# A change to a kernel

A Trainium2 kernel in Tile. Each change is traced through the code before it is run; then its result is given, and at the end why.

## The reference

~~~python
import jax, jax.numpy as jnp
from jax import lax
import numpy as np
D_MODEL = 1024
BATCH = 1
SEQ = 1024
DEPTH = 1
D_MIX = 2 * D_MODEL
CONV_W = D_MIX // 4
CONV_K = 31
RET_W = D_MIX // 4
RET_HEADS = 4
RET_HD = RET_W // RET_HEADS
RET_CHUNK = 128
MLA_W = D_MIX // 2
MLA_HEADS = 8
MLA_V_HD = MLA_W // MLA_HEADS
MLA_NOPE = 128
MLA_ROPE = 64
MLA_Q_RANK = 384
MLA_KV_RANK = 256
ATTN_BLOCK = 128
ROPE_BASE = 10000.0
EPS = 1e-6
OFF_RET = 2 * CONV_W
OFF_QLAT = OFF_RET + 3 * RET_W
OFF_KVLAT = OFF_QLAT + MLA_Q_RANK
OFF_KROPE = OFF_KVLAT + MLA_KV_RANK
OFF_GATE = OFF_KROPE + MLA_ROPE
N_IN = OFF_GATE + D_MIX
SPLIT_POINTS = (OFF_RET, OFF_QLAT, OFF_KVLAT, OFF_KROPE, OFF_GATE)
kernel_name = "hybrid_conv_retention_mla_encoder"
def rmsnorm(x, g):
    xf = x.astype(jnp.float32)
    y = xf * lax.rsqrt(jnp.mean(xf * xf, axis=-1, keepdims=True) + EPS)
    return (y * g.astype(jnp.float32)).astype(x.dtype)
def rope_tables(seq, dim, dtype):
    inv = 1.0 / (ROPE_BASE ** (jnp.arange(0, dim, 2, dtype=jnp.float32) / dim))
    ang = jnp.arange(seq, dtype=jnp.float32)[:, None] * inv[None, :]
    ang = jnp.concatenate([ang, ang], axis=-1)
    return jnp.cos(ang).astype(dtype), jnp.sin(ang).astype(dtype)
def apply_rope(x, cos, sin):
    x1, x2 = jnp.split(x, 2, axis=-1)
    return x * cos + jnp.concatenate([-x2, x1], axis=-1) * sin
def conv_module(u, dw_w, dw_b, ln_g, ln_b):
    a, b = jnp.split(u, 2, axis=-1)
    h = a * jax.nn.sigmoid(b)
    h = lax.conv_general_dilated(
        h, dw_w[:, None, :].astype(h.dtype), window_strides=(1,),
        padding=[(CONV_K // 2, CONV_K // 2)],
        dimension_numbers=('NWC', 'WIO', 'NWC'),
        feature_group_count=CONV_W) + dw_b.astype(h.dtype)
    hf = h.astype(jnp.float32)
    mu = jnp.mean(hf, axis=-1, keepdims=True)
    var = jnp.mean(jnp.square(hf - mu), axis=-1, keepdims=True)
    hn = (hf - mu) * lax.rsqrt(var + EPS) * ln_g.astype(jnp.float32) + ln_b.astype(jnp.float32)
    return jax.nn.silu(hn).astype(u.dtype)
def retention_scan(q, k, v, log_g, strict):
    B, H, S, D = q.shape
    C = RET_CHUNK
    N = S // C
    qc = q.reshape(B, H, N, C, D)
    kc = k.reshape(B, H, N, C, D)
    vc = v.reshape(B, H, N, C, D)
    idx = jnp.arange(C, dtype=jnp.float32)
    diff = idx[:, None] - idx[None, :]
    mask = (diff > 0) if strict else (diff >= 0)
    decay_in = jnp.where(mask[None], jnp.exp(log_g[:, None, None] * jnp.maximum(diff, 0.0)[None]), 0.0)
    s = jnp.einsum('bhnid,bhnjd->bhnij', qc, kc) * decay_in[None, :, None]
    inner = jnp.einsum('bhnij,bhnjd->bhnid', s, vc)
    k_dec = jnp.exp(log_g[:, None] * (C - 1 - idx)[None, :])
    kv = jnp.einsum('bhnjd,bhnje->nbhde', kc * k_dec[None, :, None, :, None], vc)
    chunk_dec = jnp.exp(log_g * C)[None, :, None, None]
    def step(state, kv_n):
        return chunk_dec * state + kv_n, state
    _, prev = lax.scan(step, jnp.zeros((B, H, D, D), q.dtype), kv)
    q_dec = jnp.exp(log_g[:, None] * (idx + 1.0)[None, :])
    cross = jnp.einsum('bhnid,nbhde->bhnie', qc * q_dec[None, :, None, :, None], prev)
    return (inner + cross).reshape(B, H, S, D)
def retention_branch(u_qkv, decay_logit, cos, sin):
    B, S, _ = u_qkv.shape
    q, k, v = jnp.split(u_qkv, 3, axis=-1)
    q = q.reshape(B, S, RET_HEADS, RET_HD)
    k = k.reshape(B, S, RET_HEADS, RET_HD)
    v = v.reshape(B, S, RET_HEADS, RET_HD)
    q = apply_rope(q, cos[:, None, :], sin[:, None, :])
    k = apply_rope(k, cos[:, None, :], sin[:, None, :]) * (RET_HD ** -0.5)
    q, k, v = [t.transpose(0, 2, 1, 3).astype(jnp.float32) for t in (q, k, v)]
    log_g = jax.nn.log_sigmoid(decay_logit.astype(jnp.float32))
    flip = lambda t: jnp.flip(t, axis=2)
    o = retention_scan(q, k, v, log_g[0], False) + flip(
        retention_scan(flip(q), flip(k), flip(v), log_g[1], True))
    mu = jnp.mean(o, axis=-1, keepdims=True)
    var = jnp.mean(jnp.square(o - mu), axis=-1, keepdims=True)
    o = (o - mu) * lax.rsqrt(var + EPS)
    return o.transpose(0, 2, 1, 3).reshape(B, S, RET_W).astype(u_qkv.dtype)
def mla_branch(q_lat, kv_lat, k_rope_raw, qa_g, w_uq, kva_g, w_ukv, cos, sin):
    B, S, _ = q_lat.shape
    q = (rmsnorm(q_lat, qa_g) @ w_uq).reshape(B, S, MLA_HEADS, MLA_NOPE + MLA_ROPE)
    q_nope = q[..., :MLA_NOPE]
    q_rope = apply_rope(q[..., MLA_NOPE:], cos[:, None, :], sin[:, None, :])
    kv = (rmsnorm(kv_lat, kva_g) @ w_ukv).reshape(B, S, MLA_HEADS, MLA_NOPE + MLA_V_HD)
    k_nope = kv[..., :MLA_NOPE]
    v = kv[..., MLA_NOPE:]
    k_rope = apply_rope(k_rope_raw, cos, sin)
    scale = (MLA_NOPE + MLA_ROPE) ** -0.5
    nb = S // ATTN_BLOCK
    def to_blocks(t):
        return t.reshape(B, nb, ATTN_BLOCK, *t.shape[2:]).swapaxes(0, 1)
    def attend(blk):
        qn, qr = blk
        s = (jnp.einsum('bqhd,bkhd->bhqk', qn, k_nope)
             + jnp.einsum('bqhr,bkr->bhqk', qr, k_rope))
        p = jax.nn.softmax(s.astype(jnp.float32) * scale, axis=-1).astype(v.dtype)
        return jnp.einsum('bhqk,bkhd->bqhd', p, v)
    o = lax.map(attend, (to_blocks(q_nope), to_blocks(q_rope)))
    return o.swapaxes(0, 1).reshape(B, S, MLA_W)
def setup_inputs(seed: int = 0) -> dict:
    key = jax.random.key(seed)
    ks = jax.random.split(key, 16)
    f32 = jnp.float32
    nrm = lambda k, shape, s: jax.random.normal(k, shape, f32) * s
    base_logit = jnp.log(2.0 ** (5.0 + jnp.arange(RET_HEADS, dtype=f32)) - 1.0)
    return {
        "x": nrm(ks[0], (BATCH, SEQ, D_MODEL), 1.0),
        "norm_g": 1.0 + nrm(ks[1], (DEPTH, D_MODEL), 0.02),
        "w_in": nrm(ks[2], (DEPTH, D_MODEL, N_IN), D_MODEL ** -0.5),
        "conv_dw_w": nrm(ks[3], (DEPTH, CONV_K, CONV_W), CONV_K ** -0.5),
        "conv_dw_b": nrm(ks[4], (DEPTH, CONV_W), 0.02),
        "conv_ln_g": 1.0 + nrm(ks[5], (DEPTH, CONV_W), 0.02),
        "conv_ln_b": nrm(ks[6], (DEPTH, CONV_W), 0.02),
        "ret_decay_logit": base_logit[None, None, :] + nrm(ks[7], (DEPTH, 2, RET_HEADS), 0.1),
        "mla_qa_g": 1.0 + nrm(ks[8], (DEPTH, MLA_Q_RANK), 0.02),
        "mla_w_uq": nrm(ks[9], (DEPTH, MLA_Q_RANK, MLA_HEADS * (MLA_NOPE + MLA_ROPE)), MLA_Q_RANK ** -0.5),
        "mla_kva_g": 1.0 + nrm(ks[10], (DEPTH, MLA_KV_RANK), 0.02),
        "mla_w_ukv": nrm(ks[11], (DEPTH, MLA_KV_RANK, MLA_HEADS * (MLA_NOPE + MLA_V_HD)), MLA_KV_RANK ** -0.5),
        "w_out": nrm(ks[12], (DEPTH, D_MIX, D_MODEL), D_MIX ** -0.5),
        "final_g": 1.0 + nrm(ks[13], (D_MODEL,), 0.02),
    }
def reference(x, norm_g, w_in, conv_dw_w, conv_dw_b, conv_ln_g, conv_ln_b, ret_decay_logit,
              mla_qa_g, mla_w_uq, mla_kva_g, mla_w_ukv, w_out, final_g):
    S = x.shape[1]
    cos_r, sin_r = rope_tables(S, RET_HD, x.dtype)
    cos_m, sin_m = rope_tables(S, MLA_ROPE, x.dtype)
    for l in range(DEPTH):
        h = rmsnorm(x, norm_g[l])
        u = h @ w_in[l]
        u_conv, u_ret, u_q, u_kv, u_kr, u_gate = jnp.split(u, SPLIT_POINTS, axis=-1)
        y_conv = conv_module(u_conv, conv_dw_w[l], conv_dw_b[l], conv_ln_g[l], conv_ln_b[l])
        y_ret = retention_branch(u_ret, ret_decay_logit[l], cos_r, sin_r)
        y_mla = mla_branch(u_q, u_kv, u_kr, mla_qa_g[l], mla_w_uq[l], mla_kva_g[l], mla_w_ukv[l], cos_m, sin_m)
        y = jnp.concatenate([y_conv, y_ret, y_mla], axis=-1) * jax.nn.silu(u_gate)
        x = x + y @ w_out[l]
    return rmsnorm(x, final_g)
_drawn_inputs = setup_inputs
def setup_inputs(seed=0):
    import zlib
    import numpy as np
    out = dict(_drawn_inputs(seed))
    spreads = {}
    factors = {'norm_g': 4.117,
     'conv_dw_b': 8.0,
     'conv_ln_g': 8.0,
     'conv_ln_b': 8.0,
     'mla_qa_g': 8.0,
     'mla_kva_g': 8.0,
     'final_g': 2.739}
    for name, (base, spread) in spreads.items():
        noise = np.random.default_rng([zlib.crc32(name.encode()), seed]).standard_normal(out[name].shape)
        drawn = base * np.exp(spread * noise) if base else spread * noise
        out[name] = __import__('jax').numpy.asarray(drawn.astype(out[name].dtype))
    for name, factor in factors.items():
        out[name] = (out[name] * factor).astype(out[name].dtype)
    return out
~~~

## The kernel

This version passes the check below. Parts that the changes do not touch are left out, as marked.

~~~python
from contextlib import ExitStack
import numpy as np
import concourse.bass as bass
import concourse.tile as tile
from concourse import bass_isa, mybir
F32 = mybir.dt.float32
F32R = mybir.dt.float32r
AF = mybir.ActivationFunctionType
ALU = mybir.AluOpType
AX = mybir.AxisListType
ADD, SUB, MUL, MAX = ALU.add, ALU.subtract, ALU.mult, ALU.max
P = 128
S = 1024
D = 1024
KT = D // P
HS = 512
CONV_K = 31
HALO = CONV_K // 2
NC_CONV = 4
RH = 4
C = 128
NCH = S // C
MH = 8
QT = 3
KVT = 2
NG = 16
EPS = 1e-6
KSCALE = 128.0 ** -0.5
SM_SCALE = 192.0 ** -0.5
UW = 256
NU = 21
VH_BUFS = 10
K_BUFS, Q_BUFS = 4, 2
P_BUFS, PT_BUFS = 3, 2
NWA = 5
NYA = 5
LTB = 3
PRO = ["up", "pp", "pp", "pv", "S", "S"]
MAIN2 = ["pp", "pp"]
BG2 = ["qk", "up", "qk", "up", "qk", "pv"]
T18, T19 = 8, 8
XN = [4, 1, 1, 1, 1, 1, 1, 1]
LASTC = [(0, 0, 256), (1, 0, HS), (0, 256, HS)]
W2_BUFS = 11
NWARM = 12
V_G, V_CW, V_CB, V_LG, V_LB, V_QG, V_KG = 0, 8, 132, 136, 140, 144, 147
NV = 149
def body(tc, xT, x, w_in, w_uqn, w_uqr, w_uk, w_uv, w_out, vecs, decay, final_g,
         t_ret, t_mla, t_idx, t_iota, idm, out):
    nc = tc.nc
    act, dve, pool, pe, sp = nc.scalar, nc.vector, nc.gpsimd, nc.tensor, nc.sync
    def stt(eng, o, a, s, b, op0, op1):
        eng.scalar_tensor_tensor(o, a, s, b, op0=op0, op1=op1)
    def tt(eng, o, a, b, op):
        eng.tensor_tensor(o, a, b, op=op)
    def split_l(eng, lo, src, hi, scale=1.0):
        stt(eng, lo, src, scale, hi.bitcast(F32), MUL, SUB)
    root = ExitStack()
    const = root.enter_context(tc.tile_pool(name="const", bufs=1, side="left"))
    psx = ExitStack()
    psp = [psx.enter_context(tc.tile_pool(name="psum", bufs=1, space=bass.MemoryType.PSUM))]
    PSB = {"qk": 3, "pp": 2, "pv": 1, "up": 2}
    cnt = [0]
    def ps(tag, w=HS):
        cnt[0] += 1
        return psp[0].tile([P, w], F32, name=f"ps{cnt[0]}", tag=tag, bufs=PSB[tag])
    MAIN = ["qk", "pp", "qk", "pp", "qk"]
    BG = ["up", "up", "pv"]
    rr = {"m": 0, "b": 0}
    def ps_main():
        rr["m"] += 1
        return ps(MAIN[rr["m"] % len(MAIN)])
    def ps_bg():
        rr["b"] += 1
        return ps(BG[rr["b"] % len(BG)])
    def mk(pl, shape, dt=F32, tag=None, bufs=None):
        cnt[0] += 1
        kw = {} if bufs is None else {"bufs": bufs}
        return pl.tile(shape, dt, name=f"{tag}{cnt[0]}", tag=tag, **kw)
    r_dram = tc.dram_tile([S], F32, name="r_dram")
    g_dram = [tc.dram_tile([P, S], F32, name=f"g_dram{i}") for i in range(NG)]
    y_dram = [tc.dram_tile([P, S], F32, name=f"y_dram{i}") for i in range(NG)]
    l_dram = [tc.dram_tile([P, S], F32, name=f"l_dram{i}") for i in range(QT + KVT + 1)]
    vec = mk(const, [P, 160], tag="vec")[:, :NV]
    rcol = mk(const, [P, KT], tag="rcol")
    eps_c = mk(const, [P, 8], tag="epsc")
    pool.memset(eps_c, -0.5)
    cwh = mk(const, [P, 144], tag="cwh")[:, :NC_CONV * CONV_K]
    ones = mk(const, [P, P], tag="ones")
    pool.memset(ones, 1.0)
    def rsqrt_col(o, a, scale, eps):
        pool.tensor_scalar(o, a, scale, eps, op0=MUL, op1=ADD)
        n = o.shape[-1]
        pool.tensor_tensor(o, o, eps_c[:, :n], op=ALU.pow)
    p1x = ExitStack()
    p1 = p1x.enter_context(tc.tile_pool(name="p1", bufs=1, side="left"))
    xH = [mk(p1, [P, S], F32R, tag=f"xH{k}") for k in range(KT)]
    xL = [mk(p1, [P, S], F32R, tag=f"xL{k}") for k in range(KT)]
    rbc = mk(p1, [P, S], tag="rbc")
    edge = mk(root.enter_context(tc.tile_pool(name="edge", bufs=1, side="right")), [P, 24], tag="edge")
    pool.memset(edge, 0.0)
    r0x = ExitStack()
    r0 = r0x.enter_context(tc.tile_pool(name="r0", bufs=1, side="right"))
    cvx = ExitStack()
    cv = cvx.enter_context(tc.tile_pool(name="cv", bufs=1, side="right"))
    ssx = mk(cv, [P, S], tag="cm")
    def load_x(k, n):
        tf = mk(cv, [P, S + 2 * HALO], tag="hp", bufs=4)[:, :S] if k < 4 else mk(cv, [P, S], tag="acc", bufs=4)
        g = vec[:, V_G + k:V_G + k + 1]
        for i in range(n):
            c = slice(i * S // n, (i + 1) * S // n)
            sp.dma_start(tf[:, c], xT[k * P:(k + 1) * P, c])
            if k == 0 and i == 0:
                pool.dma_start(vec, vecs)
                w0[0][2](0, 1)
            act.activation(xH[k][:, c], tf[:, c], AF.Identity, scale=g)
            split_l(dve, xL[k][:, c], tf[:, c], xH[k][:, c], g)
        xraw.append(tf)
    def sq_x(k):
        tf = xraw[k]
        if k == 0:
            act.activation(ssx, tf, AF.Square)
        else:
            act.activation(tf, tf, AF.Square)
            tt(dve, ssx, ssx, tf, ADD)
    xraw = []
    def load_w(u, g, steps=()):
        hi = mk(p1, [P, 4, UW], F32R, tag="wh", bufs=4)
        lo = mk(p1, [P, 4, UW], F32R, tag="wl", bufs=4)
        t = mk(p1, [P, 4, UW], tag="wraw", bufs=2)
        def piece(a, b):
            sp.dma_start(t[:, a:b], w_in[u, g, :, a:b])
            act.copy(hi[:, a:b], t[:, a:b])
            split_l(dve, lo[:, a:b], t[:, a:b], hi[:, a:b])
        if steps is None:
            return hi, lo, piece
        sp.dma_start(t, w_in[u, g])
        act.copy(hi, t)
        split_l(dve, lo, t, hi)
        return hi, lo
    def load_unit(u):
        pr = [load_w(u, 0), load_w(u, 1)]
        return [(pr[k // 4][0][:, k % 4, :], pr[k // 4][1][:, k % 4, :]) for k in range(KT)]
    def mm3(o, sh, sl, mh, ml, first, last, skip=False):
        pe.matmul(o, sh, mh, start=first, stop=False, skip_group_check=skip)
        pe.matmul(o, sh, ml, start=False, stop=False, skip_group_check=skip)
        pe.matmul(o, sl, mh, start=False, stop=last, skip_group_check=skip)
    a_half = {}
    def ev_conv(ci, hp):
        def ev(t, h, o):
            hs = slice(h * HS, (h + 1) * HS)
            if t == 0:
                a = mk(cv, [P, HS], tag="ca", bufs=4)
                dve.tensor_tensor(a, o, rbc[:, hs], op=MUL)
                a_half[ci, h] = a
            else:
                b = mk(cv, [P, HS], tag="cb", bufs=2)
                dve.tensor_tensor(b, o, rbc[:, hs], op=MUL)
                act.activation(b, b, AF.Tanh, scale=0.5)
                stt(dve, hp[:, HALO + h * HS:HALO + (h + 1) * HS], b, 1.0, a_half[ci, h], ADD, MUL)
        return ev
    def ev_gate(gi):
        def ev(t, h, o):
            hs = slice(h * HS, (h + 1) * HS)
            a = mk(p1, [P, HS], tag="ga", bufs=2)
            dve.tensor_tensor(a, o, rbc[:, hs], op=MUL)
            act.activation(a, a, AF.Silu)
            sp.dma_start(g_dram[gi + t][:, hs], a)
        return ev
    gpool = [p1, "ga", 2]
    def ev_gate_t(gi):
        def ev(t, h, o):
            hs = slice(h * HS, (h + 1) * HS)
            a = mk(gpool[0], [P, HS], tag=gpool[1], bufs=gpool[2])
            gpool[:] = gpool[3:] + gpool[:3]
            stt(dve, a, o, 0.5, rbc[:, hs], MUL, MUL)
            act.activation(o, a, AF.Tanh)
            stt(dve, a, o, 1.0, a, ADD, MUL)
            sp.dma_start(g_dram[gi + t][:, hs], a)
        return ev
    bg = []
    def tick(n):
        while n > 0 and bg:
            g = bg.pop(0)
            try:
                next(g)
                n -= 1
                if g in rrobin:
                    bg.append(g)
                else:
                    bg.insert(0, g)
            except StopIteration:
                pass
    rrobin = []
    def drain():
        tick(1 << 30)
    def run_unit(u, w, ev, nxt, per, hook=None):
        res = None
        for t in range(2):
# ... lines 200 to 220 left out
    oz = ps("pv")
# ... lines 222 to 232 left out
        wh, wl = w0[k // 4][0][:, k % 4, :], w0[k // 4][1][:, k % 4, :]
# ... lines 234 to 245 left out
    for i in range(NC_CONV):
# ... lines 247 to 250 left out
        accs.append(mk(cv, [P, S], tag="acc", bufs=4))
    def row_rsqrt(ss, scale, eps, o, d, col=None):
        if col is None:
            col = mk(const, [P, 16], tag="rrc", bufs=2)[:, :KT]
# ... lines 255 to 275 left out
    act.activation(e1, e1, AF.Exp, scale=-1.0)
# ... lines 277 to 280 left out
    NT = 9
# ... lines 282 to 291 left out
    def conv_gen(ci):
        hp, acc = hps[ci], accs[ci]
        wv = cwh[:, ci * CONV_K:(ci + 1) * CONV_K]
        dve.tensor_scalar(acc, hp[:, 0:S], wv[:, 0:1], vec[:, V_CB + ci:V_CB + ci + 1], op0=MUL, op1=ADD)
        yield
        for j in range(1, CONV_K):
            stt(dve, acc, hp[:, j:j + S], wv[:, j:j + 1], acc, MUL, ADD)
            yield
        if ci > 0:
            tt(dve, cm, accs[0] if ci == 1 else cm, acc, ADD)
            yield
# ... lines 303 to 367 left out
    for ss, n, d in ((lss, 384.0, lq_dram), (lsk, 256.0, lk_dram)):
        row_rsqrt(ss, 1.0 / n, EPS, None, d)
    def trig(pl, tag):
        c, s_ = mk(pl, [P, S], tag=tag, bufs=2), mk(pl, [P, S], tag=tag, bufs=2)
        sp.dma_start(c, t_ret[0])
        sp.dma_start(s_, t_ret[1])
        tt(pool, c, c, rbc, MUL)
        tt(pool, s_, s_, rbc, MUL)
        return c, s_
    def ev_rope(dst, tr, tmp):
        cosr, sinr = tr
        def ev(t, h, o):
            hs = slice(h * HS, (h + 1) * HS)
            a, b = tmp()
            dve.tensor_tensor(a, o, cosr[:, hs], op=MUL)
            dve.tensor_tensor(b[0:64], o[64:128], sinr[64:128, hs], op=MUL)
            dve.tensor_tensor(b[64:128], o[0:64], sinr[0:64, hs], op=MUL)
            tt(pool, dst[:, t, hs], a, b, ADD)
        return ev
    def run_v(u, w, nxt, vN, per):
        res = None
        for sp2 in range(4):
# ... lines 390 to 418 left out
    rt = rtx.enter_context(tc.tile_pool(name="rt", bufs=1, reuse_waits="tile", side="right"))
# ... lines 420 to 422 left out
    def w2():
        return mk(rt, [P, HS], tag="w2", bufs=W2_BUFS)
    big = {"n": 0, "tile": None, "t": 0}
    def w2r(h):
        if h < 2:
            return mk(rt, [P, HS], F32R, tag="w2", bufs=W2_BUFS)
        i = big["n"] % 4
        big["n"] += 1
        if i == 0:
            big["t"] = (big["t"] + 1) % 3
            big["tile"] = mk(r0, [P, 2, S], F32R, tag=("v0", "k0", "q0")[big["t"]])
        return big["tile"][:, i // 2, i % 2 * HS:(i % 2 + 1) * HS]
# ... lines 435 to 442 left out
    act.activation(gC, lg, AF.Exp, scale=float(C))
# ... lines 444 to 459 left out
        for hf in range(2):
# ... lines 461 to 494 left out
        for hf in range(2):
# ... lines 496 to 557 left out
    def hook():
        drain()
        rtx.close()
        r0x.close()
        fin = root.enter_context(tc.tile_pool(name="fin", bufs=1, reuse_waits="tile", side="right"))
        la = latx.enter_context(tc.tile_pool(name="la", bufs=1, reuse_waits="tile", side="right"))
        wt = wtx.enter_context(tc.tile_pool(name="wt", bufs=1, reuse_waits="tile", side="right"))
        late.extend([fin, la, wt])
        lx = lxx.enter_context(tc.tile_pool(name="lx", bufs=1, reuse_waits="tile", side="right"))
        late.append(lx)
        gpool[:] = [wt, "xr", 1, wt, "xs", 1]
    late, latx, wtx, lxx = [], ExitStack(), ExitStack(), ExitStack()
    wn = run_unit(20, wn, ev_gate_t(14), 21, 14, hook)
    fin, la, wt, lx = late
# ... lines 572 to 575 left out
    def wload(src, n, w, tag):
        r = mk(wt, [P, HS], tag="wr", bufs=2)[:, :n * w].rearrange("p (n w) -> p n w", n=n)
        hi = mk(wt, [P, n, w], F32R, tag="wh" + tag)
        lo = mk(wt, [P, n, w], F32R, tag="wl" + tag)
        sp.dma_start(r, src)
        act.copy(hi, r)
        split_l(dve, lo, r, hi)
        return hi, lo
    def lw_k(h):
        return wload(w_uk[h], KVT, P, "k")
    def lw_q(h):
        return wload(w_uqn[h], QT, P, "q")
    def lw_r(p):
        return wload(w_uqr[p], QT, P, "r")
    def lw_v(p):
        return wload(w_uv[p], KVT, 256, "v")
    def half(i):
        return slice(i * HS, (i + 1) * HS)
    def row_bc(pl, tag, d, h):
        t = mk(pl, [P, HS], tag=tag)
        sp.dma_start(t, d[half(h)].rearrange("(o s) -> o s", o=1).to_broadcast([P, HS]))
        return t
    krt, rows = [], {}
    def lat_rows(h):
        rows[1, h] = row_bc(fin, "rb", lk_dram, h)
        rows[0, h] = row_bc(wt, "xh", lq_dram, h)
    def lat(i, h):
        pl, tag, n = LT.pop(0)
        LT.append((pl, tag, n))
        t = mk(pl, [P, HS], tag=tag, bufs=n)
        sp.dma_start(t, l_dram[i][:, half(h)])
        g = vec[:, V_QG + i:V_QG + i + 1]
        tt(dve, t, t, rows[int(i >= QT), h], MUL)
        act.activation(lH[i][:, half(h)], t, AF.Identity, scale=g)
        split_l(dve, lL[i][:, half(h)], t, lH[i][:, half(h)], g)
    LT = [(lx, "lt", LTB)] * LTB + [(fin, "osb", 2), (fin, "g", 2)] * 2
# ... lines 612 to 614 left out
    W = {("k", 0): lw_k(0)}
# ... lines 616 to 630 left out
    psp[0] = root.enter_context(tc.tile_pool(name="psa", bufs=1, space=bass.MemoryType.PSUM, reuse_waits="tile"))
# ... lines 632 to 634 left out
    at = atx.enter_context(tc.tile_pool(name="at", bufs=1, reuse_waits="tile", side="left"))
# ... lines 636 to 638 left out
    PRO_ = list(PRO)
    def sc(tag, bufs, dt=F32):
        return mk(at, [P, HS], dt, tag=tag, bufs=bufs)
    def g_kr():
        for h in range(2):
            o = ps_up()
            pe.matmul(o, i2, krt[h], start=True, stop=True)
            act.copy(K2[0:64, half(h)], o[0:64])
            act.copy(K3[64:128, half(h)], o[64:128])
            split_l(dve, K2[64:128, half(h)], o[64:128], K3[64:128, half(h)])
            split_l(dve, K3[0:64, half(h)], o[0:64], K2[0:64, half(h)])
    def ps_up():
        tag = PRO_.pop(0) if PRO_ else "up"
        return ps(tag, 2 * HS)[:, :HS] if tag == "S" else ps(tag)
    def up3(w, lat, n, hf):
        o = ps_up()
        for k in range(n):
            mm3(o, w[0][:, k, :], w[1][:, k, :], lH[lat + k][:, half(hf)], lL[lat + k][:, half(hf)], k == 0, k == n - 1)
        return o
    def g_k(h, hf):
        o = up3(W["k", h], QT, KVT, hf)
        hi, lo = sc("kH", K_BUFS, F32R), sc("kL", K_BUFS, F32R)
        act.copy(hi, o)
        split_l(dve, lo, o, hi)
        kk[h, hf] = hi, lo
    def g_q(h, hf):
        o = up3(W["q", h], 0, QT, hf)
        hi, lo = sc("qH", Q_BUFS, F32R), sc("qL", Q_BUFS, F32R)
        act.activation(hi, o, AF.Identity, scale=SM_SCALE)
        split_l(dve, lo, o, hi, SM_SCALE)
        qq[h, hf] = hi, lo
    rst = {}
    def g_r(p, hf):
        o = up3(W["r", p], 0, QT, hf)
        xr = mk(wt, [P, HS], tag="xr")
        xs = mk(wt, [P, HS], tag="xs")
        act.copy(xr, o)
        for q in range(4):
            s0 = (q ^ 1) * 32
            sp.dma_start(xs[q * 32:(q + 1) * 32], xr[s0:s0 + 32])
        rst[p, hf] = xr, xs
    def g_r2(p, hf):
        xr, xs = rst.pop((p, hf))
        tt(pool, xr, xr, cosm[:, half(hf)], MUL)
        tt(pool, xs, xs, sinm[:, half(hf)], MUL)
        tt(pool, xr, xr, xs, ADD)
        xh = mk(wt, [P, HS], F32R, tag="xh")
        act.copy(xh, xr)
        a, b = sc("QA", 3, F32R), sc("QB", 3, F32R)
        split_l(dve, a[0:64], xr[0:64], xh[0:64])
        split_l(dve, b[0:64], xr[64:128], xh[64:128])
        act.copy(a[64:128], xh[0:64].bitcast(F32))
        act.copy(b[64:128], xh[64:128].bitcast(F32))
        q2[2 * p, hf], q2[2 * p + 1, hf] = a, b
    def g_v(p, i):
        wh, wl = W["v", p]
        o = ps_up()
        for j in range(2):
            st = 2 * i + j
            for k in range(KVT):
                ss = slice(st * P, (st + 1) * P)
                mm3(o[:, j * 256:(j + 1) * 256], lH[QT + k][:, ss], lL[QT + k][:, ss], wh[:, k, :], wl[:, k, :],
                    k == 0, k == KVT - 1)
        for j in range(2):
            kt = 2 * i + j
            oj = o[:, j * 256:(j + 1) * 256]
            hi = mk(at, [P, 256], F32R, tag="vH", bufs=VH_BUFS)
            lo = mk(at, [P, 256], F32R, tag="vL", bufs=VH_BUFS)
            act.copy(hi, oj)
            split_l(dve, lo, oj, hi)
            vv[p, kt] = hi, lo
    class Unit:
        def __init__(self, u):
            self.h, self.qh = u // 2, u % 2
            self.rs = mk(at, [P, 32], tag="rs", bufs=2)[:, :4]
            self.p = []
            self.PT = [None, None]
        def qk(self, i):
            t, j = i // 2, i % 2
            if j == 0:
                self.S = ps("S", 2 * HS)
            kh, kl = kk[self.h, j]
            qh, ql = qq[self.h, self.qh]
            Q2 = q2[self.h, self.qh]
            ts = slice(t * P, (t + 1) * P)
            o = self.S[:, half(j)]
            pe.matmul(o, qh[:, ts], kh, start=True, stop=False)
            pe.matmul(o, qh[:, ts], kl, start=False, stop=False)
            pe.matmul(o, ql[:, ts], kh, start=False, stop=False)
            pe.matmul(o, Q2[:, ts], K2[:, half(j)], start=False, stop=False)
            pe.matmul(o, Q2[:, ts], K3[:, half(j)], start=False, stop=True)
            if j == 1:
                nm = mk(at, [P, 8], tag="nm", bufs=4)[:, :1]
                dve.tensor_reduce(nm, self.S, axis=AX.X, op=MAX, negate=True)
                p = mk(at, [P, S], tag="P", bufs=P_BUFS)
                act.activation(p, self.S, AF.Exp, bias=nm, accum_out=self.rs[:, t:t + 1])
                self.p.append(p)
        def tr(self, t, j):
            if t == 0:
                self.PT[j] = [mk(at, [P, 4, HS], F32R, tag=g, bufs=PT_BUFS) for g in ("PH", "PL")]
            ph, pl = (v[:, :, t * P:(t + 1) * P] for v in self.PT[j])
            o = ps("pp")
            for c in range(4):
                pe.transpose(o[:, c * P:(c + 1) * P], self.p[t][:, (4 * j + c) * P:(4 * j + c + 1) * P], ident)
            o = o.rearrange("p (c q) -> p c q", c=4)
            act.copy(ph, o)
            split_l(dve, pl, o, ph)
        def norm(self):
            i = self.h * 2 + self.qh
            self.g = mk(fin, [P, HS], tag="g", bufs=2)
            sp.dma_start(self.g, g_dram[8 + self.h][:, half(self.qh)])
            dve.reciprocal(self.rs, self.rs)
            d = tc.dram_tile([HS], F32, name=f"rs_dram{i}")
            c = ps("pp")
            pe.transpose(c[:4, :P], self.rs, ident)
            row = mk(at, [4, P], tag="rr", bufs=2)
            act.copy(row, c[:4, :P])
            sp.dma_start(d.rearrange("(t p) -> t p", p=P), row)
            rb = mk(fin, [P, HS], tag="rb", bufs=1)
            sp.dma_start(rb, d.rearrange("(o s) -> o s", o=1).to_broadcast([P, HS]))
            tt(pool, self.g, self.g, rb, MUL)
        def pvs(self, j):
            if j == 0:
                self.pv = ps("pv")
            p, c = self.h // 2, (self.h % 2) * P
            ph, pl = self.PT[j]
            for i in range(4):
                vh, vl = vv[p, 4 * j + i]
                mm3(self.pv, vh[:, c:c + P], vl[:, c:c + P], ph[:, i], pl[:, i], j + i == 0, j + i == 4)
        def fin(self):
            o = mk(fin, [P, HS], tag="osb", bufs=2)
            tt(dve, o, self.pv, self.g, MUL)
            sp.dma_start(y_dram[8 + self.h][:, half(self.qh)], o)
    g_k(0, 0)
    g_r(0, 0)
    lat_rows(1)
    lat(3, 1)
    lat(4, 1)
    g_kr()
    g_q(0, 0)
    g_v(0, 0)
    g_r2(0, 0)
    g_k(0, 1)
    for i in range(QT):
        lat(i, 1)
    g_r(0, 1)
    g_r2(0, 1)
    lxx.close()
    sxx = ExitStack()
    def slot_plan(u):
        p, r = u // 4, u % 4
        a, b = 2 * p, 2 * p + 1
        last = p == MH // 2 - 1
        if r == 0:
            return {0: [lambda: W.update({("k", b): lw_k(b)}), lambda: g_q(a, 1)],
                    4: [lambda: g_v(p, 1)], 5: [lambda: g_v(p, 2)],
                    6: [lambda: W.update({("q", b): lw_q(b)})],
                    7: [lambda: g_v(p, 3)]}
        if r == 1:
            d = {0: [lambda: g_k(b, 0)], 1: [lambda: g_k(b, 1)], 4: [lambda: g_q(b, 0)]}
            if not last:
                d[2] = [lambda: W.update({("r", p + 1): lw_r(p + 1)})]
                d[6] = [lambda: g_r(p + 1, 0)]
                d[7] = [lambda: W.update({("v", p + 1): lw_v(p + 1)})]
            return d
        if r == 2:
            d = {0: [lambda: g_q(b, 1)]}
            if not last:
                d[1] = [lambda: g_r2(p + 1, 0), lambda: W.update({("k", a + 2): lw_k(a + 2)})]
                d[4] = [lambda: g_k(a + 2, 0)]
                d[5] = [lambda: W.update({("q", a + 2): lw_q(a + 2)})]
                d[6] = [lambda: g_k(a + 2, 1)]
            return d
        if last:
            return {}
        return {0: [lambda: g_r(p + 1, 1)], 1: [lambda: g_v(p + 1, 0)], 4: [lambda: g_q(a + 2, 0)],
                5: [lambda: g_r2(p + 1, 1)]}
    fg_y = {}
    NUN = 2 * MH
    prev = None
    for u in range(NUN):
        cur = Unit(u)
        plan = slot_plan(u)
        if u == NUN - 1:
            sxx.close()
            wtx.close()
            latx.close()
            pax = ExitStack()
            pa = pax.enter_context(tc.tile_pool(name="pa", bufs=1, reuse_waits="tile", side="right"))
            woH = [mk(pa, [P, D], F32R, tag=f"woH{k}") for k in range(NWA)]
            woL = [mk(pa, [P, D], F32R, tag=f"woL{k}") for k in range(NWA)]
            rp = [pa, 1, 1]
            def wo_load(k):
                t = mk(rp[0], [P, D], tag="wor", bufs=rp[1])
                sp.dma_start(t, w_out[k * P:(k + 1) * P, :])
                act.copy(woH[k], t)
                split_l(dve, woL[k], t, woH[k])
            def y_load(hf, k):
                if rp[0] is not pa and k % 2:
                    t = mk(fin, [P, HS], tag="g", bufs=2)
                else:
                    t = mk(rp[0], [P, HS], tag="yr", bufs=rp[2])
                pool_ = pa if k % 8 < NYA else rp[0]
                hi = mk(pool_, [P, HS], F32R, tag=f"yh{k % 8}")
                lo = mk(pool_, [P, HS], F32R, tag=f"yl{k % 8}")
                sp.dma_start(t, y_dram[k][:, half(hf)])
                act.copy(hi, t)
                split_l(dve, lo, t, hi)
                fg_y[hf, k] = hi, lo
            plan = {1 + k: [lambda k=k: wo_load(k), lambda k=k: y_load(0, k)] for k in range(NWA)}
        for i in range(8):
            cur.qk(i)
            t, j = (i // 2 - 1) % 4, i % 2
            if i < 2:
                if prev:
                    prev.tr(t, j)
                    if j == 1:
                        prev.norm()
            else:
                if prev and i in (2, 3):
                    prev.pvs(j)
                cur.tr(t, j)
                if prev and i == 3:
                    prev.fin()
            for f in plan.get(i, []):
                f()
        prev = cur
    SB = [("S",), ("S",), ("pp", "pp"), ("pv", "up")]
    def bank_pair(i):
        if i < 2:
            o = ps("S", 2 * HS)
            return [o[:, half(c)] for c in range(2)]
        return [ps(a) for a in SB[i]]
    prev.tr(3, 0)
    prev.tr(3, 1)
    prev.norm()
    ob = [bank_pair(i) for i in range(2)]
    def wo_mm(st, k, c, a=0, b=HS):
        yh, yl = fg_y[st // 4, k]
        ss = slice((st % 4) * P, (st % 4 + 1) * P)
        cs = slice(c * HS + a, c * HS + b)
        mm3(ob[st % 4][c][:, a:b], yh[:, ss], yl[:, ss], woH[k][:, cs], woL[k][:, cs], k == 0, k == NG - 1, st == 7)
    for k in range(NWA):
        for st in range(2):
            for c in range(2):
                wo_mm(st, k, c)
    prev.pvs(0)
    prev.pvs(1)
    prev.fin()
    atx.close()
    pb = root.enter_context(tc.tile_pool(name="pb", bufs=1, reuse_waits="tile", side="left"))
    rp[:] = [pb, 2, 2]
    woH += [mk(pb, [P, D], F32R, tag=f"woH{k}") for k in range(NWA, NG)]
    woL += [mk(pb, [P, D], F32R, tag=f"woL{k}") for k in range(NWA, NG)]
    fg = mk(pb, [P, D], tag="fg")
    for k in range(NWA, 8):
        wo_load(k)
        y_load(0, k)
    ob += [bank_pair(i) for i in range(2, 4)]
    for k in range(NWA):
        for st in range(2, 4):
            for c in range(2):
                wo_mm(st, k, c)
    for k in range(NWA, 8):
        for st in range(4):
            for c in range(2):
                wo_mm(st, k, c)
        wo_load(k + 3)
        y_load(0, k + 3)
    for k in range(11, NG):
        wo_load(k)
        y_load(0, k)
    sp.dma_start(fg, final_g.to_broadcast([P, D]))
    def finish(st):
        z = mk(pb, [P, D], tag="z", bufs=2)
        sp.dma_start(z, x[st * P:(st + 1) * P, :])
        s2 = mk(pb, [P, 4], tag="s2", bufs=2)
        s1 = mk(pb, [P, 2], tag="s1", bufs=2)
        o2 = ob[st % 4]
        ch = [(0, 0, HS), (1, 0, HS)] if st < 7 else LASTC
        for i, (c, a, b) in enumerate(ch):
            for k in range(8, NG):
                wo_mm(st, k, c, a, b)
            zc = z[:, c * HS + a:c * HS + b]
            tt(dve, zc, o2[c][:, a:b], zc, ADD)
            sq = mk(fin, [P, HS], tag="osb", bufs=2)[:, :b - a]
            act.activation(sq, zc, AF.Square, accum_out=s2[:, i:i + 1])
            zf = o2[c][:, a:b] if st == 7 else zc
            tt(dve, zf, zc, fg[:, c * HS + a:c * HS + b], MUL)
            if 0 < i < len(ch) - 1:
                tt(pool, s2[:, i:i + 1], s2[:, i - 1:i], s2[:, i:i + 1], ADD)
            if i == len(ch) - 2:
                pool.tensor_scalar(s1[:, 0:1], s2[:, i:i + 1], 1.0 / D, EPS, op0=MUL, op1=ADD)
        i = len(ch) - 1
        stt(dve, s1[:, 1:2], s2[:, i:i + 1], 1.0 / D, s1[:, 0:1], MUL, ADD)
        pool.tensor_tensor(s1[:, 1:2], s1[:, 1:2], eps_c[:, :1], op=ALU.pow)
        for c in range(2):
            zf = o2[c] if st == 7 else z[:, half(c)]
            if c == 0:
                act.activation(z[:, half(c)], zf, AF.Identity, scale=s1[:, 1:2])
            else:
                dve.tensor_scalar(z[:, half(c)], zf, s1[:, 1:2], None, op0=MUL)
            sp.dma_start(out[st * P:(st + 1) * P, half(c)], z[:, half(c)])
    for st in range(4):
        finish(st)
    for k in range(8):
        y_load(1, k)
    for st in range(4, 8):
        ob[st % 4] = bank_pair(st % 4)
        for c in range(2):
            for k in range(8):
                wo_mm(st, k, c)
        if st == 7:
            for k in range(8, NG):
                y_load(1, k)
    for st in range(4, 8):
        finish(st)
    pax.close()
    root.close()
def _tables():
    f = np.float32
    pos = np.arange(S, dtype=f)
    def cs(dim):
        inv = (f(1.0) / (f(10000.0) ** (np.arange(0, dim, 2, dtype=f) / f(dim)))).astype(f)
        ang = (pos[:, None] * inv[None, :]).astype(f)
        ang = np.concatenate([ang, ang], axis=-1)
        return np.cos(ang).astype(f), np.sin(ang).astype(f)
    c, s = cs(128)
    sgn = np.where(np.arange(128) < 64, 1.0, -1.0).astype(f)
    t_ret = np.stack([c.T, (s * sgn).T])
    c, s = cs(64)
    sg = np.where(np.arange(64) < 32, -1.0, 1.0).astype(f)
    ss = s * sg
    t_mla = np.stack([np.concatenate([c, c], 1).T * f(SM_SCALE), np.concatenate([ss, ss], 1).T * f(SM_SCALE),
                      np.concatenate([c, ss], 1).T])
    i = np.arange(128, dtype=f)
    t_idx = np.stack([np.maximum(i[None, :] - i[:, None], 0), np.maximum(i[:, None] - i[None, :], 0)], axis=1)
    t_iota = np.zeros((128, 2, 128), f)
    t_iota[:, 0, :] = i[None, :] + 1
    t_iota[:, 1, 0] = i
    t_iota[:, 1, 1] = 127 - i
    eye = np.eye(128, dtype=f)
    e2 = np.tile(np.eye(64, dtype=f), (2, 2))
    idm = np.stack([eye, e2])
    return [np.ascontiguousarray(a.astype(f)) for a in (t_ret, t_mla, t_idx, t_iota, idm)]
def _cols():
    r = lambda a, n: list(range(a, a + n))
    cols = []
    for t in range(4):
# ... lines 988 to 997 left out
def layout(inputs):
    a = {k: np.asarray(v) for k, v in inputs.items()}
    x = a["x"][0]
    def pt(v):
        return np.ascontiguousarray(v.reshape(-1, 128).T)
    def kp(v, w):
        return v.reshape(-1, P, v.shape[1] // w, w).transpose(2, 1, 0, 3)
# ... lines 1005 to 1011 left out
    res = dict(
        xT=x.T, x=x, w_in=a["w_in"][0][:, _cols()].reshape(2, 4, P, NU, UW).transpose(3, 0, 2, 1, 4),
        w_uqn=kp(uq[:, :, :128].reshape(384, 1024), P), w_uqr=kp(uq[:, :, 128:].reshape(384, 512), P),
        w_uk=kp(ukv[:, :, :128].reshape(256, 1024), P), w_uv=kp(ukv[:, :, 128:].reshape(256, 1024), 256),
        w_out=a["w_out"][0], vecs=vecs, decay=a["ret_decay_logit"][0].reshape(1, 8),
        final_g=a["final_g"].reshape(1, 1024),
        t_ret=t_ret, t_mla=t_mla, t_idx=t_idx, t_iota=t_iota, idm=idm)
    return {k: np.ascontiguousarray(v) for k, v in res.items()}
def kernel(**inputs):
    import concourse.bacc as _bacc
    from concourse.bass_utils import run_bass_kernel_spmd as _run
    arrays = layout(inputs)
    nc = _bacc.Bacc("TRN2", target_bir_lowering=False, num_devices=1)
    feeds, args = {}, {}
    for name, v in arrays.items():
        feeds[f"in_{name}_dram"] = v
        args[name] = nc.dram_tensor(f"in_{name}_dram", v.shape, mybir.dt.from_np(v.dtype), kind="ExternalInput").ap()
    o = nc.dram_tensor("out_0_dram", (S, D), F32, kind="ExternalOutput").ap()
    with tile.TileContext(nc, schedule_with_timeline_sim=True) as tc:
        body(tc, out=o, **args)
    r = _run(nc, [feeds], core_ids=[0])
    return r.results[0]["out_0_dram"].reshape(1, S, D)
~~~

## The check

Each version is built for the chip and then run in the instruction-level simulator with its race detector on. The run must end, and the outputs must be finite and agree with the reference within bounds. A version can fail by a data race, a semaphore race, a deadlock, NaN or inf, wrong values, a read of memory that it has not written, or a refusal by the build. The simulator fills memory that was never written with NaN and refuses most reads of bytes that still belong to an earlier tile. Tile gives a tile its slot at its first write; tiles of one tag take their slots in the order in which the code first writes them, while other ready work may be reordered; a deadlock over slots is found when the kernel is built.

## Change 1, to the kernel above

~~~diff
--- before.py
+++ after.py
@@ -32,15 +32,12 @@
 VH_BUFS = 10
 K_BUFS, Q_BUFS = 4, 2
 P_BUFS, PT_BUFS = 3, 2
-NWA = 5
-NYA = 5
 LTB = 3
 PRO = ["up", "pp", "pp", "pv", "S", "S"]
 MAIN2 = ["pp", "pp"]
 BG2 = ["qk", "up", "qk", "up", "qk", "pv"]
 T18, T19 = 8, 8
 XN = [4, 1, 1, 1, 1, 1, 1, 1]
-LASTC = [(0, 0, 256), (1, 0, HS), (0, 256, HS)]
 W2_BUFS = 11
 NWARM = 12
 V_G, V_CW, V_CB, V_LG, V_LB, V_QG, V_KG = 0, 8, 132, 136, 140, 144, 147
@@ -81,6 +78,8 @@
     g_dram = [tc.dram_tile([P, S], F32, name=f"g_dram{i}") for i in range(NG)]
     y_dram = [tc.dram_tile([P, S], F32, name=f"y_dram{i}") for i in range(NG)]
     l_dram = [tc.dram_tile([P, S], F32, name=f"l_dram{i}") for i in range(QT + KVT + 1)]
+    wt_dram = [tc.dram_tile([P, D], F32, name=f"wt_dram{i}") for i in range(16)]
+    yc_dram = [tc.dram_tile([P, HS], F32, name=f"yc_dram{i}") for i in range(32)]
     vec = mk(const, [P, 160], tag="vec")[:, :NV]
     rcol = mk(const, [P, KT], tag="rcol")
     eps_c = mk(const, [P, 8], tag="epsc")
@@ -785,6 +784,32 @@
     g_r2(0, 1)
     lxx.close()
     sxx = ExitStack()
+    sx = sxx.enter_context(tc.tile_pool(name="sx", bufs=1, reuse_waits="tile", side="right"))
+    def w_comb(k):
+        a, b = mk(sx, [P, D], tag="sc", bufs=3), mk(sx, [P, D], tag="sc", bufs=3)
+        for r, t in ((k, a), (k + 8, b)):
+            for n in range(2):
+                sp.dma_start(t[:, half(n)], w_out[r * P:(r + 1) * P, half(n)])
+        b11, b12, b21, b22 = a[:, half(0)], a[:, half(1)], b[:, half(0)], b[:, half(1)]
+        tt(pool, b11, b12, b11, SUB)
+        tt(pool, b12, b22, b12, SUB)
+        tt(pool, b22, b22, b11, SUB)
+        tt(pool, b21, b21, b22, SUB)
+        for i, t in enumerate((a, b)):
+            for n in range(2):
+                sp.dma_start(wt_dram[2 * k + i][:, half(n)], t[:, half(n)])
+    def y_comb(k, a, b):
+        a11, a21, a12, a22 = a[:, half(0)], a[:, half(1)], b[:, half(0)], b[:, half(1)]
+        for t, r, hf in ((a11, k, 0), (a21, k, 1), (a12, k + 8, 0), (a22, k + 8, 1)):
+            sp.dma_start(t, y_dram[r][:, half(hf)])
+        tt(pool, a22, a21, a22, ADD)
+        tt(pool, a21, a11, a21, SUB)
+        tt(pool, a11, a22, a11, SUB)
+        tt(pool, a12, a12, a11, SUB)
+        for i, t in enumerate((a22, a11, a21, a12)):
+            sp.dma_start(yc_dram[4 * k + i], t)
+    def y_bg(k):
+        y_comb(k, mk(sx, [P, D], tag="sc", bufs=3), mk(sx, [P, D], tag="sc", bufs=3))
     def slot_plan(u):
         p, r = u // 4, u % 4
         a, b = 2 * p, 2 * p + 1
@@ -813,7 +838,6 @@
             return {}
         return {0: [lambda: g_r(p + 1, 1)], 1: [lambda: g_v(p + 1, 0)], 4: [lambda: g_q(a + 2, 0)],
                 5: [lambda: g_r2(p + 1, 1)]}
-    fg_y = {}
     NUN = 2 * MH
     prev = None
     for u in range(NUN):
@@ -825,27 +849,37 @@
             latx.close()
             pax = ExitStack()
             pa = pax.enter_context(tc.tile_pool(name="pa", bufs=1, reuse_waits="tile", side="right"))
-            woH = [mk(pa, [P, D], F32R, tag=f"woH{k}") for k in range(NWA)]
-            woL = [mk(pa, [P, D], F32R, tag=f"woL{k}") for k in range(NWA)]
-            rp = [pa, 1, 1]
-            def wo_load(k):
-                t = mk(rp[0], [P, D], tag="wor", bufs=rp[1])
-                sp.dma_start(t, w_out[k * P:(k + 1) * P, :])
-                act.copy(woH[k], t)
-                split_l(dve, woL[k], t, woH[k])
-            def y_load(hf, k):
-                if rp[0] is not pa and k % 2:
-                    t = mk(fin, [P, HS], tag="g", bufs=2)
-                else:
-                    t = mk(rp[0], [P, HS], tag="yr", bufs=rp[2])
-                pool_ = pa if k % 8 < NYA else rp[0]
-                hi = mk(pool_, [P, HS], F32R, tag=f"yh{k % 8}")
-                lo = mk(pool_, [P, HS], F32R, tag=f"yl{k % 8}")
-                sp.dma_start(t, y_dram[k][:, half(hf)])
+            grp = [pa]
+            def operand(src_, k, g, tag):
+                t = mk(grp[-1], [P, HS], tag="raw", bufs=3)
+                hi = mk(grp[g], [P, HS], F32R, tag=f"{tag}h{k}")
+                lo = mk(grp[g], [P, HS], F32R, tag=f"{tag}l{k}")
+                sp.dma_start(t, src_)
                 act.copy(hi, t)
                 split_l(dve, lo, t, hi)
-                fg_y[hf, k] = hi, lo
-            plan = {1 + k: [lambda k=k: wo_load(k), lambda k=k: y_load(0, k)] for k in range(NWA)}
+                return hi, lo
+            def wo(k, n):
+                return w_out[k * P:(k + 1) * P, half(n)]
+            def yo(k, hf):
+                return y_dram[k][:, half(hf)]
+            def wc(k, i):
+                return wt_dram[2 * k + i // 2][:, half(i % 2)]
+            def yc(k, i):
+                return yc_dram[4 * k + i]
+            SRC = {1: lambda k: (yo(k, 0), wo(k, 0)), 7: lambda k: (yc(k, 2), wc(k, 1)),
+                   2: lambda k: (yo(k + 8, 0), wo(k + 8, 0)), 6: lambda k: (yc(k, 1), wc(k, 3)),
+                   4: lambda k: (yo(k + 8, 1), wc(k, 2)), 5: lambda k: (yc(k, 0), wc(k, 0)),
+                   3: lambda k: (yc(k, 3), wo(k + 8, 1))}
+            GRP = {1: 0, 7: 1, 2: 0, 6: 1, 4: 0, 5: 1, 3: 0}
+            opd = {}
+            def pload(p, k):
+                ya, wb = SRC[p](k)
+                opd[p, k] = operand(ya, k, GRP[p], "oy"), operand(wb, k, GRP[p], "ow")
+            plan = {i: [lambda i=i: pload(1, i)] for i in range(8)}
+        if u >= 1 and u <= 8:
+            plan.setdefault(3, []).append(lambda k=u - 1: w_comb(k))
+        if u >= 2 and u % 2 == 0 and u <= 14:
+            plan.setdefault(6, []).append(lambda k=u // 2 - 1: y_bg(k))
         for i in range(8):
             cur.qk(i)
             t, j = (i // 2 - 1) % 4, i % 2
@@ -863,96 +897,110 @@
             for f in plan.get(i, []):
                 f()
         prev = cur
-    SB = [("S",), ("S",), ("pp", "pp"), ("pv", "up")]
-    def bank_pair(i):
-        if i < 2:
-            o = ps("S", 2 * HS)
-            return [o[:, half(c)] for c in range(2)]
-        return [ps(a) for a in SB[i]]
     prev.tr(3, 0)
     prev.tr(3, 1)
     prev.norm()
-    ob = [bank_pair(i) for i in range(2)]
-    def wo_mm(st, k, c, a=0, b=HS):
-        yh, yl = fg_y[st // 4, k]
-        ss = slice((st % 4) * P, (st % 4 + 1) * P)
-        cs = slice(c * HS + a, c * HS + b)
-        mm3(ob[st % 4][c][:, a:b], yh[:, ss], yl[:, ss], woH[k][:, cs], woL[k][:, cs], k == 0, k == NG - 1, st == 7)
-    for k in range(NWA):
+    setb = [o[:, half(c)] for o in (ps("S", 2 * HS), ps("S", 2 * HS)) for c in range(2)]
+    def prod(bank, p, k, st, first, last, a=0, b=HS):
+        (yh, yl), (wh, wl) = opd[p, k]
+        ss = slice(st * P, (st + 1) * P)
+        mm3(bank[st][:, a:b], yh[:, ss], yl[:, ss], wh[:, a:b], wl[:, a:b], first, last, True)
+    for k in range(6):
         for st in range(2):
-            for c in range(2):
-                wo_mm(st, k, c)
+            prod(setb, 1, k, st, k == 0, False)
     prev.pvs(0)
     prev.pvs(1)
     prev.fin()
     atx.close()
     pb = root.enter_context(tc.tile_pool(name="pb", bufs=1, reuse_waits="tile", side="left"))
-    rp[:] = [pb, 2, 2]
-    woH += [mk(pb, [P, D], F32R, tag=f"woH{k}") for k in range(NWA, NG)]
-    woL += [mk(pb, [P, D], F32R, tag=f"woL{k}") for k in range(NWA, NG)]
+    grp += [pb, pb]
+    z = [mk(pb, [P, D], tag=f"z{st}") for st in range(8)]
+    p1s = [mk(pb, [P, HS], tag=f"pr1{st}") for st in range(4)]
+    p7s = [mk(pb, [P, HS], tag=f"pr7{st}") for st in range(4)]
     fg = mk(pb, [P, D], tag="fg")
-    for k in range(NWA, 8):
-        wo_load(k)
-        y_load(0, k)
-    ob += [bank_pair(i) for i in range(2, 4)]
-    for k in range(NWA):
+    for k in range(7):
+        pload(7, k)
+    y_comb(7, z[6], z[7])
+    pload(7, 7)
+    seta = [ps(t) for t in ("pp", "pp", "pv", "up")]
+    for k in range(6):
         for st in range(2, 4):
-            for c in range(2):
-                wo_mm(st, k, c)
-    for k in range(NWA, 8):
+            prod(setb, 1, k, st, k == 0, False)
+    for k in range(6, 8):
         for st in range(4):
-            for c in range(2):
-                wo_mm(st, k, c)
-        wo_load(k + 3)
-        y_load(0, k + 3)
-    for k in range(11, NG):
-        wo_load(k)
-        y_load(0, k)
+            prod(setb, 1, k, st, False, k == 7)
+    for st in range(4):
+        act.copy(p1s[st], setb[st])
+    def product(bank, p, nxt, fresh):
+        for k in range(8):
+            for st in range(4):
+                prod(bank, p, k, st, fresh and k == 0, k == 7)
+            if nxt is not None:
+                pload(nxt, k)
+    s2 = [mk(pb, [P, 4], tag=f"s2{st}") for st in range(8)]
+    s1 = [mk(pb, [P, 2], tag=f"s1{st}") for st in range(8)]
+    for k in range(8):
+        pload(2, k)
+    product(seta, 7, 6, True)
+    for st in range(4):
+        act.copy(p7s[st], seta[st])
+    for st in range(4):
+        sp.dma_start(z[st], x[st * P:(st + 1) * P, :])
     sp.dma_start(fg, final_g.to_broadcast([P, D]))
-    def finish(st):
-        z = mk(pb, [P, D], tag="z", bufs=2)
-        sp.dma_start(z, x[st * P:(st + 1) * P, :])
-        s2 = mk(pb, [P, 4], tag="s2", bufs=2)
-        s1 = mk(pb, [P, 2], tag="s1", bufs=2)
-        o2 = ob[st % 4]
-        ch = [(0, 0, HS), (1, 0, HS)] if st < 7 else LASTC
-        for i, (c, a, b) in enumerate(ch):
-            for k in range(8, NG):
-                wo_mm(st, k, c, a, b)
-            zc = z[:, c * HS + a:c * HS + b]
-            tt(dve, zc, o2[c][:, a:b], zc, ADD)
-            sq = mk(fin, [P, HS], tag="osb", bufs=2)[:, :b - a]
-            act.activation(sq, zc, AF.Square, accum_out=s2[:, i:i + 1])
-            zf = o2[c][:, a:b] if st == 7 else zc
-            tt(dve, zf, zc, fg[:, c * HS + a:c * HS + b], MUL)
-            if 0 < i < len(ch) - 1:
-                tt(pool, s2[:, i:i + 1], s2[:, i - 1:i], s2[:, i:i + 1], ADD)
-            if i == len(ch) - 2:
-                pool.tensor_scalar(s1[:, 0:1], s2[:, i:i + 1], 1.0 / D, EPS, op0=MUL, op1=ADD)
-        i = len(ch) - 1
-        stt(dve, s1[:, 1:2], s2[:, i:i + 1], 1.0 / D, s1[:, 0:1], MUL, ADD)
-        pool.tensor_tensor(s1[:, 1:2], s1[:, 1:2], eps_c[:, :1], op=ALU.pow)
+    for st in range(4):
+        tt(pool, p7s[st], p7s[st], p1s[st], ADD)
+    product(setb, 2, 4, False)
+    for st in range(4, 8):
+        sp.dma_start(z[st], x[st * P:(st + 1) * P, :])
+    def part(st, c, bank, i, a=0, b=HS):
+        zc = z[st][:, c * HS + a:c * HS + b]
+        tt(dve, zc, bank[:, a:b], zc, ADD)
+        sq = mk(fin, [P, HS], tag="osb", bufs=2)[:, :b - a]
+        act.activation(sq, zc, AF.Square, accum_out=s2[st][:, i:i + 1])
+        zf = bank[:, a:b] if st == 3 and c == 1 else zc
+        tt(dve, zf, zc, fg[:, c * HS + a:c * HS + b], MUL)
+    def close(st, n):
+        for i in range(1, n - 1):
+            tt(pool, s2[st][:, i:i + 1], s2[st][:, i - 1:i], s2[st][:, i:i + 1], ADD)
+        pool.tensor_scalar(s1[st][:, 0:1], s2[st][:, n - 2:n - 1], 1.0 / D, EPS, op0=MUL, op1=ADD)
+    def store(st, n, bank=None):
+        stt(dve, s1[st][:, 1:2], s2[st][:, n - 1:n], 1.0 / D, s1[st][:, 0:1], MUL, ADD)
+        pool.tensor_tensor(s1[st][:, 1:2], s1[st][:, 1:2], eps_c[:, :1], op=ALU.pow)
         for c in range(2):
-            zf = o2[c] if st == 7 else z[:, half(c)]
+            zf = bank if bank is not None and c == 1 else z[st][:, half(c)]
             if c == 0:
-                act.activation(z[:, half(c)], zf, AF.Identity, scale=s1[:, 1:2])
+                act.activation(z[st][:, half(c)], zf, AF.Identity, scale=s1[st][:, 1:2])
             else:
-                dve.tensor_scalar(z[:, half(c)], zf, s1[:, 1:2], None, op0=MUL)
-            sp.dma_start(out[st * P:(st + 1) * P, half(c)], z[:, half(c)])
+                dve.tensor_scalar(z[st][:, half(c)], zf, s1[st][:, 1:2], None, op0=MUL)
+            sp.dma_start(out[st * P:(st + 1) * P, half(c)], z[st][:, half(c)])
     for st in range(4):
-        finish(st)
-    for k in range(8):
-        y_load(1, k)
-    for st in range(4, 8):
-        ob[st % 4] = bank_pair(st % 4)
+        part(st, 0, setb[st], 0)
+    for st in range(4):
         for c in range(2):
+            tt(pool, z[4 + st][:, half(c)], z[4 + st][:, half(c)], p7s[st], ADD)
+        tt(pool, z[st][:, half(1)], z[st][:, half(1)], p1s[st], ADD)
+    product(seta, 6, 5, True)
+    for st in range(4):
+        zc = z[4 + st][:, half(0)]
+        tt(dve, zc, seta[st], zc, ADD)
+    product(setb, 4, 3, True)
+    for st in range(4):
+        part(4 + st, 0, setb[st], 0)
+        close(4 + st, 2)
+    product(seta, 5, None, False)
+    for st in range(4):
+        part(4 + st, 1, seta[st], 1)
+        store(4 + st, 2)
+    for st in range(4):
+        ch = [(0, HS)] if st < 3 else [(0, 256), (256, HS)]
+        n = 1 + len(ch)
+        for i, (a, b) in enumerate(ch):
             for k in range(8):
-                wo_mm(st, k, c)
-        if st == 7:
-            for k in range(8, NG):
-                y_load(1, k)
-    for st in range(4, 8):
-        finish(st)
+                prod(seta, 3, k, st, False, k == 7, a, b)
+            part(st, 1, seta[st], 1 + i, a, b)
+            if i == n - 3 or n == 2:
+                close(st, n)
+        store(st, n, seta[st] if st == 3 else None)
     pax.close()
     root.close()
 def _tables():
~~~

### Trace

1. Hunks in order.
 - Constants: `NWA`, `NYA`, `LASTC` removed.
 - DRAM: `wt_dram` (16 × [P, D]) and `yc_dram` (32 × [P, HS]) added.
 - Pool `sx` (right side, tag "sc", bufs=3), with `w_comb`, `y_comb`, `y_bg`.
 - `fg_y` removed.
 - Unit 15: `operand`, `SRC`, `GRP`, `pload` replace `wo_load`/`y_load`; pool `pa` now holds tags `oyh0..owl7` and "raw". The plan gains `w_comb` and `y_bg`.
 - Tail: `bank_pair`, `wo_mm`, `finish` replaced by `prod`, `product`, `part`, `close`, `store` over `setb` (two "S" tiles) and `seta` (pp, pp, pv, up).

2. Removed names. Are any still used? `NWA` served `woH`, the plan and the tail; `LASTC` served `finish`; `fg_y` served `y_load` and `wo_mm`. All of those users go too. `sxx` already existed with its close in unit 15, before `wtx.close()` and `latx.close()`. The right side was edge, fin, la, wt, lx; lx is closed, so sx is on top and closes first.

3. Algebra of the weights. With B11, B12 = rows k and B21, B22 = rows k+8: `tt(pool, b11, b12, b11, SUB)` gives T1 = B12−B11; b12 becomes T3 = B22−B12, with the old b12 still intact; b22 becomes T2 = B22−T1; b21 becomes B21−T2. `wc` indices 0..3 are T1, T3, B21−T2, T2.

4. Algebra of y. a22 = A21+A22 = S1, then a21 = A11−A21 = S3, a11 = S1−A11 = S2, a12 = A12−S2 = S4. The stores `(a22, a11, a21, a12)` make `yc` indices S1, S2, S3, S4. `SRC` then gives P1 = A11·B11, P7 = S3·T3, P2 = A12·B21, P6 = S2·T2, P4 = A22·(B21−T2), P5 = S1·T1, P3 = S4·B22. Each pair matches a Winograd product.

5. Do the sums reach the four blocks? setb = P1, copied to p1s; `product(setb, 2, 4, False)` gives P1+P2, block (0,0). p7s = P7+P1 is added to both halves of z[4..7]; p1s to z[0..3] half 1. seta = P6 freshly, added to z[4..7] half 0; then setb = P4: x+P1+P7+P6+P4, block (1,0). seta accumulates P5: x+P1+P7+P6+P5, block (1,1). seta accumulates P3: x+P1+P6+P5+P3, block (0,1). All four hold.

6. Are DRAM bytes written before being read? `w_comb(k)` runs at u = 1..8, so k = 0..7. `y_bg(k)` runs at u = 2k+2, i = 6. The latest need is `y_dram[8+k]` half 1, written by `fin` of unit 2k+1, called in unit 2k+2 at i = 3, just before. First: u=2, k=0. Middle: u=8, k=3. Last: u=14, k=6. k=7 is `y_comb(7, z[6], z[7])`, after `prev.fin()` of unit 15, and `pload(7, 7)` follows it. In unit 15 the plan loads only `y_dram[0..7]` and `w_out`. The Trainium skill, on DMA, says a shared queue does not order a read behind an earlier write; the scratch buffers are `tc.dram_tile`, so the dependency is tracked and waited on through semaphores.

7. "sc" slots. A call writes a, then b. With three slots, the next a takes the third and the next b takes the slot of the previous a, freed by its stores. Those stores depend on Pool ops of the previous call only. No cycle. In `y_comb` a is also first written before b.

8. Operand slots, one buffer each. P1, P2, P4, P3 share pa; P7, P6, P5 share pb. `pload(2, k)` is traced after all P1 matmuls. `product(seta, 7, 6, True)` does four matmuls on k and then loads P6's k; P2→P4, P6→P5 and P4→P3 follow the same order, always the slot's next user. Could "raw" block? A raw tile waits for an hi slot held by earlier matmuls, whose operands came from earlier raw tiles; order is monotone. Before pb opens, raw lives in pa; afterwards `grp[-1]` is pb.

9. PSUM start bits. P1 for st 0,1 runs k=0..5 before `pvs`; st 2,3 do k=0..5 afterwards; then k=6,7 run for all four. Each setb[st] is its own 512-column bank, cleared once at k==0. P2 opens without start: the Trainium skill's PSUM page says bits stay set until the next start in that bank and engine reads do not alter them, so it adds. The same holds for P5 and P3 on seta. `skip` is True on all of them.

10. The split last tile. For st=3, columns 0..255 finish k=0..7, then `part` writes its product with fg into that half of seta[3]. The second half's matmuls have start=False, so they leave the first half's bits and data alone. Both engines touch one bank; Tile serializes them. The DVE write is fp32 with SBUF inputs, legal. `store` reads the full bank for half 1 and z for half 0, which `part(3, 0)` scaled.

11. Statistics. n=2: col 0 goes to s1 col 0 by `close`, and col 1 is added in `store`. n=3, st=3: `i == n - 3` fires at i=0 after col 1 is written; the loop adds col 0 into col 1; `store` uses col 2. For z[4..7], `close(4 + st, 2)` precedes `store`. Every column read has been written by an accum output.

12. Operands. Pool ops touch only SBUF tiles (sc, z, p1s, p7s, s2, s1, eps_c). DVE adds take one PSUM input. ScalarE copies PSUM to SBUF. seta's pp tiles follow norm's and the transposes' tiles; pv follows `fin`'s read. x loads into z[6], z[7] overwrite y_comb's data; the stores of it are tracked as earlier readers.

13. Space in the tail, bytes. pa: 32·2048 + 3·2048 = 71680. pb: 65536 + 6144 + z 32768 + p1s 8192 + p7s 8192 + fg 4096 + 16 small at 32 = 125440. fin: 4096 + 4096 + 2048 = 10240. Sum 207360. Printed const tiles: 640+32+32+576+512+128 = 1920; edge 96. That is 209376 against about 212992. Identity tiles in left-out lines plausibly add 1024. The old tail was 67584+127104+10240 = 204928, so growth is 2432. It fits on printed lines, with about 2.5 KiB for unseen constants.

14. Space with sx. Printed at tags: 16384+8192+12288+20480+256+128+12288+32768+1024 = 103808; K2 and K3 as [P, S] 8192; fin 10240; wt 22528; lH/lL as [P, S] 40960; cosm/sinm 8192; sx 12288. Sum 206208, about 209.2 thousand with constants. It also fits, narrowly, and lx (at least 6144) has gone. Declarations of la are left out, so this total is an estimate.

15. Accuracy. Operand sums are fp32 and then split hi/lo as before; Winograd's extra additions enlarge the error only by a modest factor over a three-product fp32r scheme. The DRAM round trip is exact.

16. Weighing. No step found a fault. The riskiest accesses are the reads of `yc_dram` and `wt_dram`, closed by `y_bg` at i=6 after `prev.fin()` at i=3 and by `y_comb(7, z[6], z[7])` before `pload(7, 7)`. The remaining doubt is SBUF space, which rests partly on left-out allocations. The forecast is a pass.

Verdict before the run: it passes the check (chance of passing: 80 in 100).

### Result

The version passed the check. It also gave the right result on a Trainium2 chip.

## Why change 1 passed

A near version produced NaN or inf:

~~~text
NonfiniteError: yc_dram30_148 has 65536 nan elements, 100%
~~~

From that version to this one:

~~~diff
--- before.py
+++ after.py
@@ -919,6 +919,8 @@
     p7s = [mk(pb, [P, HS], tag=f"pr7{st}") for st in range(4)]
     fg = mk(pb, [P, D], tag="fg")
-    for k in range(8):
+    for k in range(7):
         pload(7, k)
+    y_comb(7, z[6], z[7])
+    pload(7, 7)
     seta = [ps(t) for t in ("pp", "pp", "pv", "up")]
     for k in range(6):
@@ -928,5 +930,4 @@
         for st in range(4):
             prod(setb, 1, k, st, False, k == 7)
-    y_comb(7, z[6], z[7])
     for st in range(4):
         act.copy(p1s[st], setb[st])
~~~

The easiest place to break is the last combined block. `y_comb(7, ...)` needs `y_dram[15]` half 1, which only unit 15 writes, in `prev.fin()` after the unit loop. It therefore cannot run in the background as `y_bg(0)` to `y_bg(6)` do. Its first consumer is `pload(7, 7)`, which through `yc(k, 2)` reads `yc_dram[4 * 7 + 2]`, that is `yc_dram[30]`.

The lines that keep it right are `for k in range(7):`, then `y_comb(7, z[6], z[7])`, then `pload(7, 7)`: the store of S3 into `yc_dram[30]` is traced before the load.

The near version ran `pload(7, k)` for all eight k first and called `y_comb(7, ...)` only after the P1 products. Its message names `yc_dram30_148` with 65536 NaN elements: 128 × 512, the whole tile, as the check fills memory never written.

The deciding rule comes from the code's trace order: Tile orders a load behind a store traced before it, not one traced later. The blocks k = 0 to 6 are safe because `y_bg(k)` sits at i = 6 of unit 2k+2, after `prev.fin()` at i = 3.

The trace in hindsight. Step 6 decided it, with step 16: `y_comb(7, z[6], z[7])` follows unit 15's `prev.fin()` and `pload(7, 7)` follows it, and the second half of that order is what the near version lacked.

Step 8 is false in "does four matmuls on k": `prod` calls `mm3`, which issues three, so each k has twelve matmuls over four `st`. The slot-order argument is unaffected.

Step 16 is wrong to credit `y_bg` and `y_comb` with closing the reads of `wt_dram`: they write only `yc_dram`, and `wt_dram` is written by `w_comb` in units 1 to 8, as step 6 says.

The byte totals in steps 13 and 14 recount correctly (209376, 204928, 206208). Both rested partly on left-out allocations, including a guessed 1024 bytes of identity tiles and the shapes of `K2`, `K3`, `lH`, `lL`. The result settles that the space fits and that the accuracy estimated in step 15 lies within the bounds.

To carry over. When operands are precombined into DRAM scratch and one block's inputs arrive last, check block by block, the last above all, that the combining store is traced before the load of that same tile.
